# A change to a kernel

A Trainium2 kernel in raw Bass. Each change is traced through the code before it is run; then its result is given, and at the end why.

## The inputs

From the reference program:

~~~python
D_MODEL = 1024
BATCH = 1
SEQ = 256
DEPTH = 2
ATTN_HEADS = 8
HEAD_DIM = 64
ATTN_WIDTH = ATTN_HEADS * HEAD_DIM
LRU_BLOCKS = 8
LRU_BLOCK_W = 64
LRU_WIDTH = LRU_BLOCKS * LRU_BLOCK_W
MIX_WIDTH = ATTN_WIDTH + LRU_WIDTH
IN_COLS = 3 * ATTN_WIDTH + 2 * LRU_WIDTH
DILATED_PAIRS = ((128, 1), (512, 4), (2048, 16))
Q_BLOCK = 128
ROT_DIM = HEAD_DIM // 4
ROPE_THETA = 500000.0
ATTN_SCALE = 1.0 / math.sqrt(HEAD_DIM)
NEG_INF = -1e30
CONV_W = 4
LRU_C = 8.0
D_FF = 3584
N_EXPERTS = 8
TOP_K = 2
N_DENSE = (DEPTH + 1) // 2
N_MOE = DEPTH // 2
RMS_EPS = 1e-6
kernel_name = "hymba_dilated_rglru_moe_trunk"
_drawn_inputs = setup_inputs
def setup_inputs(seed: int = 0) -> dict:
    key = jax.random.key(seed)
    ks = jax.random.split(key, 26)
    f32 = jnp.float32
    def nrm(k, shape, fan_in):
        return jax.random.normal(k, shape, f32) * (fan_in ** -0.5)
    def gain(k, shape):
        return 1.0 + 0.02 * jax.random.normal(k, shape, f32)
    x = jax.random.normal(ks[0], (BATCH, SEQ, D_MODEL), f32)
    offset = jax.random.randint(ks[1], (BATCH, 1), 0, 4096, dtype=jnp.int32)
    positions = (offset + jnp.arange(SEQ, dtype=jnp.int32)[None, :]).astype(jnp.int32)
    u = jax.random.uniform(ks[2], (DEPTH, LRU_WIDTH), f32, 0.9, 0.999)
    a0 = u ** (1.0 / LRU_C)
    lru_lambda = jnp.log(a0) - jnp.log1p(-a0)
    return {
        "x": x,
        "positions": positions,
        "pre_mix_g": gain(ks[3], (DEPTH, D_MODEL)),
        "w_in": nrm(ks[4], (DEPTH, D_MODEL, IN_COLS), D_MODEL),
        "conv_w": nrm(ks[5], (DEPTH, CONV_W, LRU_WIDTH), CONV_W),
        "conv_b": 0.02 * jax.random.normal(ks[6], (DEPTH, LRU_WIDTH), f32),
        "w_rgate": nrm(ks[7], (DEPTH, LRU_BLOCKS, LRU_BLOCK_W, LRU_BLOCK_W), LRU_BLOCK_W),
        "b_rgate": 0.02 * jax.random.normal(ks[8], (DEPTH, LRU_WIDTH), f32),
        "w_igate": nrm(ks[9], (DEPTH, LRU_BLOCKS, LRU_BLOCK_W, LRU_BLOCK_W), LRU_BLOCK_W),
        "b_igate": 0.02 * jax.random.normal(ks[10], (DEPTH, LRU_WIDTH), f32),
        "lru_lambda": lru_lambda,
        "attn_out_g": gain(ks[11], (DEPTH, ATTN_WIDTH)),
        "lru_out_g": gain(ks[12], (DEPTH, LRU_WIDTH)),
        "w_out": nrm(ks[13], (DEPTH, MIX_WIDTH, D_MODEL), MIX_WIDTH),
        "post_mix_g": gain(ks[14], (DEPTH, D_MODEL)),
        "pre_ffn_g": gain(ks[15], (DEPTH, D_MODEL)),
        "post_ffn_g": gain(ks[16], (DEPTH, D_MODEL)),
        "dense_w_gate": nrm(ks[17], (N_DENSE, D_MODEL, D_FF), D_MODEL),
        "dense_w_up": nrm(ks[18], (N_DENSE, D_MODEL, D_FF), D_MODEL),
        "dense_w_down": nrm(ks[19], (N_DENSE, D_FF, D_MODEL), D_FF),
        "router_w": nrm(ks[20], (N_MOE, D_MODEL, N_EXPERTS), D_MODEL),
        "moe_w_gate": nrm(ks[21], (N_MOE, N_EXPERTS, D_MODEL, D_FF), D_MODEL),
        "moe_w_up": nrm(ks[22], (N_MOE, N_EXPERTS, D_MODEL, D_FF), D_MODEL),
        "moe_w_down": nrm(ks[23], (N_MOE, N_EXPERTS, D_FF, D_MODEL), D_FF),
    }
def setup_inputs(seed=0):
    import zlib
    import numpy as np
    out = dict(_drawn_inputs(seed))
    spreads = {}
    factors = {'b_rgate': 8.0, 'b_igate': 8.0}
    for name, (base, spread) in spreads.items():
        noise = np.random.default_rng([zlib.crc32(name.encode()), seed]).standard_normal(out[name].shape)
        drawn = base * np.exp(spread * noise) if base else spread * noise
        out[name] = __import__('jax').numpy.asarray(drawn.astype(out[name].dtype))
    for name, factor in factors.items():
        out[name] = (out[name] * factor).astype(out[name].dtype)
    return out
~~~

## The kernel

This version passes the check below. Parts that the changes do not touch are left out, as marked.

~~~python
from contextlib import ExitStack
import math
import numpy as np
import concourse.bass as bass
from concourse import mybir
F32 = mybir.dt.float32
F32R = mybir.dt.float32r
I32 = mybir.dt.int32
ALU = mybir.AluOpType
ACT = mybir.ActivationFunctionType
AX_X = mybir.AxisListType.X
P = 128
T = 256
TT = T // P
D = 1024
DK = D // P
LAYERS = 2
HEADS, DH = 8, 64
AW = HEADS * DH
LW = 512
LJ = LW // P
# ... lines 22 to 26 left out
EPS = 1e-6
# ... lines 28 to 63 left out
for _l in range(LAYERS):
# ... lines 65 to 71 left out
PARAM_COLS = [("conv_w", LAYERS * LJ * TAPS),
              ("conv_b", LAYERS * LJ), ("b_rgate", LAYERS * LJ), ("b_igate", LAYERS * LJ),
              ("lru_lambda", LAYERS * LJ), ("attn_out_g", LAYERS * LJ), ("lru_out_g", LAYERS * LJ),
# ... lines 75 to 78 left out
def columns(table):
    at, out = 0, {}
    for name, n in table:
# ... lines 82 to 108 left out
PRE_MIX, ATTN, POST_MIX, PRE_FFN, POST_FFN = range(5)
def stat(layer, which, tt):
    return (layer * 5 + which) * TT + tt
def build(nc, x, positions, consts, params, gains, gate_blocks, in_units, out_units,
          dense_gate, dense_up, dense_down, moe_gate, moe_up, moe_down, out):
    with ExitStack() as ctx:
        def sb(name, shape, dt=F32):
            return ctx.enter_context(nc.sbuf_tensor(name, shape, dt))
        def sem(name):
            return ctx.enter_context(nc.semaphore(name))
# ... lines 119 to 121 left out
        xs = sb("xs", [P, TT, D])
        hn = sb("hn", [P, TT, D])
        hT_both = sb("hT_both", [P, DK, 2, T], F32R)
        gain = sb("gain", [P, 2, D])
        q_lo0 = sb("q_lo0", [P, 2, T], F32R)
        k_lo0 = sb("k_lo0", [P, 2, T], F32R)
        qk = sb("qk", [P, TT, 2 * AW])
# ... lines 129 to 136 left out
        ones = sb("ones", [P, P])
        con = sb("con", [P, NCON])
        par = sb("par", [P, NPAR])
        rw_hi = sb("rw_hi", [P, DK, EXPERTS], F32R)
        rw_lo = sb("rw_lo", [P, DK, EXPERTS], F32R)
        pos_i = sb("pos_i", [P, TT], I32)
        small = sb("small", [P, 4, TT, HALF])
        cs = sb("cs", [P, 2, TT, HALF])
        sp = sb("sp", [P, 4, LAYERS * LJ])
        negmax = sb("negmax", [P, 2, TT])
# ... lines 147 to 155 stand in the diff
        epsR = sb("epsR", [P, LAYERS, TT])
        eps = sb("eps", [P, 1])
        lg = sb("lg", [P, 6, TT, EXPERTS])
        top = sb("top", [P, 6, TT])
        mask_te = sb("mask_te", [P, TT, EXPERTS])
        slot = sb("slot", [P, TT, EXPERTS])
        cnt = sb("cnt", [P, EXPERTS])
        cand = sb("cand", [P, 3, NCAND])
        is_cand = sb("is_cand", [P, NEXTRA, NCAND])
        cand_work = sb("cand_work", [P, NEXTRA, NCAND])
# ... lines 166 to 178 left out
        v_at = hn[:, :, 0:AW]
        o_at = hn[:, :, AW:2 * AW]
        rot_at = hn[:, :, AW:AW + 4 * HEADS * HALF].rearrange("p t (a h d) -> p t a h d", a=4, d=HALF)
# ... lines 182 to 203 left out
        def cc(name, a=None, b=None):
            lo, hi = CON[name]
            return con[:, lo + (a or 0):(lo + b) if b is not None else hi]
# ... lines 207 to 210 left out
        x_loaded = [sem(f"x_loaded{i}") for i in range(TT)]
        consts_loaded = sem("consts_loaded")
        params_loaded = sem("params_loaded")
        pos_loaded = sem("pos_loaded")
        pre_gain_loaded = sem("pre_gain_loaded")
        gain_loaded = sem("gain_loaded")
        blocks_loaded = [sem(f"blocks_loaded{i}") for i in range(2)]
        unit_loaded = [sem(f"unit_loaded{i}") for i in range(RING)]
        hi_ready = sem("hi_ready")
        lo_ready = sem("lo_ready")
# ... lines 221 to 228 stand in the diff
        hT_ready = sem("hT_ready")
        angles_ready = sem("angles_ready")
        cs_ready = sem("cs_ready")
        explam_ready = sem("explam_ready")
        sp_ready = sem("sp_ready")
        rw_hi_ready = sem("rw_hi_ready")
        u_evac = sem("u_evac")
        conv_ready = sem("conv_ready")
        gelu_ready = sem("gelu_ready")
        gates_mm = sem("gates_mm")
# ... lines 239 to 245 left out
        msR_ready = sem("msR_ready")
        epsR_ready = sem("epsR_ready")
        sqrtR_ready = sem("sqrtR_ready")
# ... lines 249 to 309 left out
        x_rows = nc.dram_tensor("x_rows", ((NITEM + 1) * C, D), F32, kind="Internal").ap()
        y_rows = nc.dram_tensor("y_rows", (NITEM * C, D), F32, kind="Internal").ap()
# ... lines 312 to 315 left out
        def _(sync):
# ... lines 317 to 346 left out
            with sync.If(extras > 0):
                with sync.Fori(0, extras) as j:
                    expert = sync.value_load(extra_i[0:1, bass.ds(j + 1, 1)], min_val=0, max_val=EXPERTS - 1)
                    item_loads(j + (EXPERTS - 1), expert)
            item_loads(extras + (EXPERTS - 1), EXPERTS - 1, final=True)
            for o in range(2 * TT):
                tt, d = o // 2, slice((o % 2) * 512, (o % 2 + 1) * 512)
                sync.wait_ge(out_ready, o + 1)
                sync.dma_start(out[tt][:, d], xs[:, tt, d]).then_inc(stored, 16)
            sync.wait_ge(stored, 16 * 2 * TT)
# ... lines 357 to 382 stand in the diff
                        pool.wait_ge(y_stored, 32)
                        pool.wait_ge(dest_ready, 1)
                        for j in range(2):
                            for tt in range(TT):
                                pool.indirect_dma_start(
                                    out=x_rows, out_offset=bass.IndirectOffsetOnAxis(ap=dest_i[:, j, tt:tt + 1], axis=0),
                                    in_=hn[:, tt, :], in_offset=None).then_inc(scattered, 16)
                        pool.wait_ge(y_all, 1)
                        for tt in range(TT):
# ... lines 392 to 397 left out
        def _(pe):
# ... lines 399 to 405 left out
                for _ in range(n):
                    pe.matmul(ps[bank], ones[:, :], ones[:, :].unsqueeze(1).to_broadcast([P, 4, P]),
                              start=True, stop=True)
            def half_at(h):
                return w_hi[:, h % AHEAD, :], w_lo[:, h % AHEAD, :]
            def cols(w, lo, n, width):
                return lambda k: tuple(v[:, k * width + lo:k * width + lo + n] for v in w)
            def hT(k, a=0, b=T):
                return hT_hi[:, k, a:b], hT_lo[:, k, a:b]
# ... lines 415 to 421 stand in the diff
                for tt in range(TT):
                    if n > 0 and tt == 1:
                        warm(1, 2)
                    for b, bank in enumerate(NORM_BANKS):
                        if b % 2 == 0:
                            pe.wait_ge(hn_ready, 2 * (TT * n + tt) + b // 2 + 1)
                        for k in (2 * b, 2 * b + 1):
                            mm = pe.transpose(ps[bank][:, (k % 2) * T + tt * P:(k % 2) * T + tt * P + P],
                                              hn[:, tt, k * P:(k + 1) * P], ident)
# ... lines 431 to 433 left out
            def norm_wait(layer, which, s):
                pe.wait_ge(hT_ready, 4 * (2 * layer + (which == PRE_FFN)) + 2 * (s + 1))
            def channels(n, bank, layer=None):
                for s in range(2):
                    if layer is not None:
                        norm_wait(layer, PRE_MIX, s)
# ... lines 440 to 456 left out
            def last_rows(n, stationary):
                pe.wait_ge(lo_ready, 2 * n + 2)
                for tt in range(TT):
                    for s in range(2):
                        for half in range(2):
                            w = cols(half_at(2 * n + s), half * 512, 512, D)(0)
# ... lines 463 to 467 left out
            def mixer(layer):
                first = PRE_AT[("in", layer, 0)]
                norm_transposes(layer, PRE_MIX)
# ... lines 471 to 489 left out
                def turn_heads(half, bank):
                    pe.wait_ge(rot_ready, TT * (2 * layer + half + 1))
                    pe.wait_ge(qk_evac, 2 * layer + half + 1)
                    for t in range(4):
                        for tt in range(TT):
                            mm = pe.transpose(ps[bank + t // 2][:, (t % 2) * T + tt * P:(t % 2) * T + tt * P + P],
                                              qk[:, tt, half * AW + t * P:half * AW + (t + 1) * P], ident)
# ... lines 497 to 517 left out
                pe.wait_ge(msR_ready, layer + 1)
                turn_heads(1, 6)
                def scores(h):
# ... lines 521 to 525 left out
                    for i in range(2):
                        rows, half, t = slice(i * DH, (i + 1) * DH), h // 4, h // 2
                        pair.append([(q_hi[rows, t, :], q_lo[half][rows, t % 2, :]),
                                     (k_hi[rows, t, :], k_lo[half][rows, t % 2, :])])
# ... lines 530 to 556 left out
                def project(n, s, k, tiles=range(TT)):
                    if 0 in tiles:
                        pe.wait_ge(lo_ready, 2 * n + s + 1)
                    for tt in tiles:
                        for half in range(2):
                            w = cols(half_at(2 * n + s), half * 512, 512, D)(0)
# ... lines 563 to 592 left out
                for b in range(2):
                    for k in (2 * b, 2 * b + 1):
                        for tt in range(TT):
                            mm = pe.transpose(ps[b][:, (k % 2) * T + tt * P:(k % 2) * T + tt * P + P],
                                              o_at[:, tt, k * P:(k + 1) * P], ident)
# ... lines 598 to 604 left out
            def dense():
                norm_transposes(0, PRE_FFN)
                for n, (kind, c) in enumerate(DENSE_UNITS):
# ... lines 608 to 620 left out
                    for s in range(2):
                        if (kind, c) == ("gate", 0):
                            norm_wait(0, PRE_FFN, s)
                        pe.wait_ge(lo_ready, 2 * n + s + 1)
                        if kind == "down":
                            f = FPC * (c % 2) + s
                            for tt in range(TT):
                                a = (act_hi[:, f, tt * P:(tt + 1) * P], act_lo[:, f, tt * P:(tt + 1) * P])
                                for half in range(2):
                                    w = cols(half_at(2 * n + s), half * 512, 512, D)(0)
# ... lines 631 to 645 left out
            norm_transposes(1, PRE_FFN)
            for k in range(DK):
                if k % 4 == 0:
                    norm_wait(1, PRE_FFN, k // 4)
# ... lines 650 to 684 left out
            def expert_item(item, final):
# ... lines 686 to 690 left out
                for n, (kind, c, i) in enumerate(EXPERT_UNITS):
# ... lines 692 to 708 left out
                    if final and (kind, c, i) == ("down", ENC - 1, 1):
                        h = 2 * (NPRE + n)
                        pe.wait_ge(lo_ready, item * (2 * NEU) + (h + 2))
                        for half in range(2):
                            for s in range(2):
                                f, at = 2 + s, slice((c % 2) * P, (c % 2 + 1) * P)
                                mm = product(ps[4 + half], (act_hi[:, f, at], act_lo[:, f, at]),
                                             cols(half_at(h + s), half * 512, 512, D)(0), start=False, stop=(s == 1))
# ... lines 717 to 720 left out
                    for s in range(2):
                        h = 2 * (NPRE + n) + s
                        pe.wait_ge(lo_ready, item * (2 * NEU) + (h + 1))
                        if kind == "down":
                            f = 2 * i + s
                            a = (act_hi[:, f, (c % 2) * P:(c % 2 + 1) * P], act_lo[:, f, (c % 2) * P:(c % 2 + 1) * P])
                            for half in range(2):
                                w = cols(half_at(h), half * 512, 512, D)(0)
# ... lines 729 to 740 left out
            pe.wait_ge(pick_gT_ready, 1)
            pe.wait_ge(ye0_ready, 1)
            for o, bank in enumerate(COMB_BANKS):
                half, tt = o // 2, o % 2
                if o == 2:
                    pe.wait_ge(ye1_ready, 1)
                pe.matmul(ps[bank], pick_gT[:, tt * P:(tt + 1) * P],
                          ye[:, half * 512:(half + 1) * 512], start=True, stop=True).then_inc(comb_ready, 1)
        @block.scalar
        def _(act):
# ... lines 751 to 757 stand in the diff
                    act.dma_start(blocks[h * 64:(h + 1) * 64, :, :, h * 64:(h + 1) * 64],
                                  gate_blocks[layer, h]).then_inc(blocks_loaded[h], 16)
                load_post_gain(2 * layer)
            def load_post_gain(n):
                act.wait_ge(x_updated, TT * n)
                act.dma_start(gain[:, 1, :], gains[LAYERS * 2 + n:LAYERS * 2 + n + 1]
                              .partition_broadcast(P)).then_inc(gain_loaded, 16)
            def load_pre_gain(n):
                act.wait_ge(hn_ready, 2 * TT * n)
                act.dma_start(gain[:, 0, :], gains[n:n + 1].partition_broadcast(P)).then_inc(pre_gain_loaded, 16)
            split_next = [0]
            def split_hi(h, item=None):
                n = h // 2
                loaded, done = 16 * (n // RING + 1), h - AHEAD + 1
                if item is not None:
                    loaded, done = item * (16 * NEU // RING) + loaded, item * (2 * NEU) + done
                if h % 2 == 0:
                    act.wait_ge(unit_loaded[n % RING], loaded)
                if h >= AHEAD:
                    act.wait_ge(half_done, done)
                act.activation(w_hi[:, h % AHEAD, :], ring[:, n % RING, (h % 2) * HCOLS:(h % 2 + 1) * HCOLS],
                               ACT.Copy).then_inc(hi_ready, 1)
            def keep_up(units, halves=AHEAD):
# ... lines 781 to 791 stand in the diff
                    if s == 0:
                        act.wait_ge(x_loaded[tt], 16)
                    else:
                        act.wait_ge(x_updated, TT * (s - 1) + tt + 1)
                    sumsq(stat(layer, which, tt), xs[:, tt, :])
            def tokens_of(tt):
                return psum[:, 2 + 2 * tt:4 + 2 * tt, :].rearrange("p a b -> p (a b)")
            def norm_hi(layer, which):
                n = 2 * layer + (which == PRE_FFN)
                for b, bank in enumerate(NORM_BANKS):
                    if n == 0 and b == 2:
                        keep_up(0, 1)
                    act.wait_ge(norm_tr, 4 * n + b + 1)
                    act.activation(hT_hi[:, 2 * b:2 * b + 2, :], ps[bank].rearrange("p (a t) -> p a t", a=2),
                                   ACT.Copy).then_inc(hT_hi_ready, 1)
            def small_functions():
                act.wait_ge(params_loaded, 16)
                a, b = PAR["router_w"]
                act.activation(rw_hi[:, :, :], par[:, a:b].rearrange("p (k e) -> p k e", k=DK),
                               ACT.Copy).then_inc(rw_hi_ready, 1)
                act.wait_ge(angles_ready, 1)
# ... lines 813 to 818 stand in the diff
                norm_hi(layer, PRE_MIX)
                keep_up(first)
                if layer == 0:
                    small_functions()
                load_layer(layer)
                load_pre_gain(2 * layer + 1)
                for i in range(2):
                    act.wait_ge(half_done, 2 * (first + i + 1))
                    act.activation(u_pad[:, 2 * i:2 * i + 2, TAPS - 1:], psum[:, 2 * i:2 * i + 2, 0:T],
                                   ACT.Copy).then_inc(u_evac, 1)
# ... lines 829 to 837 left out
                for j in range(LJ):
                    act.wait_ge(gates_mm, LJ * layer + j + 1)
                    bank = ps[j]
                    act.activation(lru_a[:, j, :], bank[:, 0:T], ACT.Sigmoid, bias=pc("b_rgate", layer * LJ + j))
                    act.activation(lru_b[:, j, :], bank[:, T:2 * T], ACT.Sigmoid,
                                   bias=pc("b_igate", layer * LJ + j)).then_inc(sigmoids, 1)
                act.wait_ge(sigmoids, LJ * (layer + 1))
                for j in range(LJ):
                    act.activation(lru_d[:, j, :], lru_a[:, j, :], ACT.Exp,
                                   scale=sp[:, 2, layer * LJ + j:layer * LJ + j + 1]).then_inc(decay_ready, 1)
                act.wait_ge(decay_ready, LJ * (layer + 1))
                for j in range(LJ):
                    act.activation(lru_a[:, j, :], lru_a[:, j, :], ACT.Tanh,
                                   scale=sp[:, 3, layer * LJ + j:layer * LJ + j + 1]).then_inc(tanh_ready, 1)
                keep_up(first + 5)
                act.wait_ge(tanh_ready, LJ * (layer + 1))
                act.activation(lru_a[:, :, :], lru_a[:, :, :], ACT.Sqrt).then_inc(sqrt_ready, 1)
# ... lines 855 to 871 left out
                for h in range(HEADS):
                    act.wait_ge(masked_ready, HEADS * layer + h + 1)
                    for tt, c in enumerate((slice(0, P), slice(P, 3 * P))):
                        ins = act.activation(probs[:, h % 2, c], masked[:, h % 2, c], ACT.Exp, scale=-1.0,
                                             bias=negmax[:, h % 2, tt:tt + 1], accum_out=den[:, h, tt:tt + 1])
                    ins.then_inc(probs_ready, 1)
                    if h == 1:
                        keep_up(first + 8, AHEAD + 1)
                    if h == 2:
                        values_out(1)
                        for j in range(LJ):
                            ins = act.activation(hT_hi[:, LJ + j, :], lru_y[:, j, :], ACT.Identity,
                                                 scale=pc("lru_out_g", layer * LJ + j))
                        ins.then_inc(mixR_hi, 1)
                    if h == 3:
                        keep_up(first + 9)
                    if h == 4:
# ... lines 889 to 897 stand in the diff
                    for k in (2 * b, 2 * b + 1):
                        ins = act.activation(hT_hi[:, k, :], ps[b][:, (k % 2) * T:(k % 2 + 1) * T], ACT.Identity,
                                             scale=pc("attn_out_g", layer * LJ + k))
                    ins.then_inc(mixA_hi, 1)
# ... lines 902 to 910 stand in the diff
                if layer + 1 < LAYERS:
                    load_pre_gain(2 * layer + 2)
                keep_up(first + 14)
            mixer(0)
            n0 = PRE_AT[("gate", 0, 0)]
            for n, (kind, c) in enumerate(DENSE_UNITS):
                if (kind, c) == ("gate", 2):
                    act.wait_ge(rows_zero, 1)
                    act.dma_start(x_rows.rearrange("(m c) d -> c m d", c=C),
                                  flat(lru_g).unsqueeze(1).to_broadcast([P, NITEM + 1, D])).then_inc(y_stored, 16)
                    act.dma_start(y_rows[(EXPERTS - 1) * C:, :].rearrange("(m c) d -> c m d", c=C),
                                  flat(lru_g).unsqueeze(1).to_broadcast([P, NEXTRA + 1, D])).then_inc(y_stored, 16)
# ... lines 923 to 930 left out
                                   ACT.Copy).then_inc(up_copied, 1)
                if n + 1 < len(DENSE_UNITS):
                    keep_up(n0 + n + 1)
                if kind == "gate":
                    act.wait_ge(gate_summed, c + 1)
                    act.activation(silu[:, c % 2, :].rearrange("p (f t) -> p f t", f=FPC), gate_sum,
                                   ACT.Silu).then_inc(silu_ready, 1)
                if kind == "up":
                    act.wait_ge(prod_ready, c + 1)
# ... lines 940 to 945 stand in the diff
            sumsq(stat(0, POST_FFN, 1), tokens_of(1))
            sumsq_x(1, PRE_MIX)
            mixer(1)
            act.wait_ge(top_diff, 1)
            act.activation(top[:, 3, :], top[:, 2, :], ACT.Exp).then_inc(exp_diff, 1)
            def tok_hi(first):
                for b, bank in enumerate((7, 3)):
                    act.wait_ge(gathered, first + (b + 1))
                    act.activation(hT_hi[:, 4 * b:4 * b + 4, 0:C], ps[bank].rearrange("p (k c) -> p k c", k=4),
# ... lines 955 to 958 left out
            def expert_item(item, final):
# ... lines 960 to 963 left out
                for n, (kind, c, i) in enumerate(EXPERT_UNITS):
# ... lines 965 to 971 left out
                    if final and (kind, c, i) == ("gate", 1, 0):
                        act.wait_ge(y_stored, item * 16 + 32)
                        act.activation(ssq[:, 0:1], eps[:, :], ACT.Copy).then_inc(y_all, 1)
# ... lines 975 to 985 left out
                            act.wait_ge(y_stored, item * 16 + 32)
                            act.activation(ye, psum[:, 4:6, :].rearrange("p a b -> p (a b)"),
                                           ACT.Copy).then_inc(ye_ready, 1)
                            act.wait_ge(ye_ready, item + 1)
                            act.dma_start(y_items[item], ye).then_inc(y_stored, 16)
                    for s in range(2):
                        h = 2 * (NPRE + n) + s + AHEAD
                        if not final or h < 2 * (NPRE + NEU):
                            split_hi(h, item)
# ... lines 995 to 1000 stand in the diff
        @block.vector
        def _(dve):
            links = [0]
            def link(ins):
                links[0] += 1
                ins.then_inc(dve_chain, 1)
                dve.wait_ge(dve_chain, links[0])
            split_next = [0]
            def split_lo(h, item=None):
                ready = h + 1 if item is None else item * (2 * NEU) + (h + 1)
                dve.wait_ge(hi_ready, ready)
                dve.tensor_tensor(w_lo[:, h % AHEAD, :],
                                  ring[:, (h // 2) % RING, (h % 2) * HCOLS:(h % 2 + 1) * HCOLS],
                                  w_hi[:, h % AHEAD, :].bitcast(F32), ALU.subtract).then_inc(lo_ready, 1)
            def keep_up(units, halves=AHEAD):
                while split_next[0] < 2 * units + halves:
                    split_lo(split_next[0])
# ... lines 1018 to 1026 stand in the diff
                dve.wait_ge(consts_loaded, 16)
                link(dve.tensor_copy(top[:, 0, :], pos_i[:, :]))
                for tt in range(TT):
                    link(dve.tensor_scalar(small[:, 0, tt, :], cc("inv_freq"), top[:, 0, tt:tt + 1], None, ALU.mult))
                magic = 12582912.0
                link(dve.tensor_scalar(small[:, 1, :, :], small[:, 0, :, :], 1.0 / (2 * math.pi), None, ALU.mult))
                link(dve.tensor_scalar(small[:, 1, :, :], small[:, 1, :, :], magic, None, ALU.add))
                link(dve.tensor_scalar(small[:, 1, :, :], small[:, 1, :, :], magic, None, ALU.subtract))
                c1 = 6.28125
                c2 = 0.0019350051879882812
                c3 = 2 * math.pi - c1 - c2
                for c in (c1, c2, c3):
                    link(dve.scalar_tensor_tensor(out=small[:, 0, :, :], in0=small[:, 1, :, :], scalar=-c,
                                                  in1=small[:, 0, :, :], op0=ALU.mult, op1=ALU.add))
                lim = 3.1415925
                link(dve.tensor_scalar(small[:, 2, :, :], small[:, 0, :, :], -lim, lim, ALU.max, ALU.min))
                link(dve.tensor_scalar(small[:, 0, :, :], small[:, 0, :, :], math.pi / 2, None, ALU.add))
                link(dve.tensor_scalar(small[:, 1, :, :], small[:, 0, :, :], math.pi, -2 * math.pi, ALU.is_gt, ALU.mult))
                link(dve.tensor_tensor(small[:, 0, :, :], small[:, 0, :, :], small[:, 1, :, :], ALU.add))
# ... lines 1046 to 1057 left out
            def softplus():
                dve.wait_ge(explam_ready, 2)
                link(dve.tensor_scalar(sp[:, 0, :], sp[:, 1, :], 2.0, None, ALU.add))
                link(dve.reciprocal(sp[:, 0, :], sp[:, 0, :]))
                link(dve.tensor_tensor(sp[:, 0, :], sp[:, 0, :], sp[:, 1, :], ALU.mult))
                link(dve.tensor_tensor(sp[:, 1, :], sp[:, 0, :], sp[:, 0, :], ALU.mult))
                link(dve.tensor_scalar(sp[:, 2, :], sp[:, 1, :], 1.0 / 17, None, ALU.mult))
                for m in (15, 13, 11, 9, 7, 5, 3):
                    link(dve.scalar_tensor_tensor(out=sp[:, 2, :], in0=sp[:, 2, :], scalar=1.0 / m, in1=sp[:, 1, :],
                                                  op0=ALU.add, op1=ALU.mult))
                link(dve.scalar_tensor_tensor(out=sp[:, 2, :], in0=sp[:, 2, :], scalar=1.0, in1=sp[:, 0, :],
                                              op0=ALU.add, op1=ALU.mult))
                link(dve.tensor_scalar(sp[:, 1, :], lam, -1.0, 0.0, ALU.mult, ALU.max))
                link(dve.tensor_scalar(sp[:, 1, :], sp[:, 1, :], 4.0, None, ALU.mult))
# ... lines 1072 to 1083 stand in the diff
                for b, bank in enumerate(NORM_BANKS):
                    if n == 0 and b == 2:
                        keep_up(0, 1)
                    dve.wait_ge(hT_hi_ready, 4 * n + b + 1)
                    minus(hT_lo[:, 2 * b:2 * b + 2, :], ps[bank].rearrange("p (a t) -> p a t", a=2),
                          hT_hi[:, 2 * b:2 * b + 2, :]).then_inc(hT_ready, 1)
            def post_norm(layer, which, src):
                dve.wait_ge(gain_loaded, 16 * (2 * layer + (which == POST_FFN) + 1))
                for tt in range(TT):
                    r = stat(layer, which, tt)
# ... lines 1094 to 1100 stand in the diff
                return psum[:, 2 + 2 * tt:4 + 2 * tt, :].rearrange("p a b -> p (a b)")
            def rotate(layer, half, tt):
                heads = qk[:, tt, half * AW:(half + 1) * AW].rearrange("p (h d) -> p h d", d=DH)
                rot = rot_at[:, tt, :, :, :]
                t1, t2 = heads[:, :, 0:HALF], heads[:, :, HALF:ROT]
                sin = cs[:, 0, tt, :].unsqueeze(1).to_broadcast([P, HEADS, HALF])
                cos = cs[:, 1, tt, :].unsqueeze(1).to_broadcast([P, HEADS, HALF])
                if half + tt > 0:
                    dve.wait_ge(rot_ready, TT * (2 * layer + half) + tt)
                dve.tensor_tensor(rot[:, 0, :, :], t1, cos, ALU.mult)
# ... lines 1111 to 1114 left out
                dve.tensor_tensor(t2, rot[:, 2, :, :], rot[:, 3, :, :], ALU.add).then_inc(rot_ready, 1)
            def mixer(layer):
                first = PRE_AT[("in", layer, 0)]
                normalise(layer, PRE_MIX)
# ... lines 1119 to 1126 left out
                for j in range(LJ):
                    dve.wait_ge(u_evac, 2 * layer + j // 2 + 1)
                    w = [pc("conv_w", (layer * LJ + j) * TAPS + t) for t in range(TAPS)]
                    link(dve.tensor_scalar(lru_y[:, j, :], u_pad[:, j, 0:T], w[0], pc("conv_b", layer * LJ + j),
                                           ALU.mult, ALU.add))
                    for t in range(1, TAPS):
                        ins = dve.scalar_tensor_tensor(out=lru_y[:, j, :], in0=u_pad[:, j, t:t + T], scalar=w[t],
                                                       in1=lru_y[:, j, :], op0=ALU.mult, op1=ALU.add)
# ... lines 1135 to 1144 left out
                link(dve.scalar_tensor_tensor(out=flat(lru_b), in0=flat(lru_d), scalar=1.0, in1=flat(lru_b),
                                              op0=ALU.add, op1=ALU.mult))
                keep_up(first + 5)
                def heads_in(half):
                    dve.wait_ge(half_done, 2 * (first + 6 + 2 * half))
                    dve.tensor_copy(qk[:, :, half * AW:(half + 1) * AW],
# ... lines 1151 to 1160 left out
                for j in range(LJ):
                    ins = dve.tensor_tensor_scan(lru_a[:, j, :], lru_d[:, j, :], lru_b[:, j, :], 0.0,
                                                 ALU.mult, ALU.add)
# ... lines 1164 to 1176 left out
                dve.tensor_scalar(msR[:, :], sums[:, :, 0], 1.0 / LW, EPS, ALU.mult, ALU.add).then_inc(msR_ready, 1)
                dve.wait_ge(msR_ready, layer + 1)
                dve.tensor_scalar(epsR[:, layer, :], msR[:, :], EPS, None, ALU.mult).then_inc(epsR_ready, 1)
# ... lines 1180 to 1182 left out
                def mask_head(h):
# ... lines 1184 to 1187 left out
                    for tt, c, of_mask in ((0, slice(0, P), cc("mask", P, T)), (1, slice(P, 3 * P), cc("mask"))):
                        ins = dve.tensor_tensor_reduce(masked[:, h % 2, c], bank[:, c], of_mask, -SCALE, -3 * SCALE * NEG,
                                                       ALU.add, ALU.min, negmax[:, h % 2, tt:tt + 1])
# ... lines 1191 to 1217 left out
                        keep_up(first + 9, AHEAD + 1)
                    if h == 6:
                        keep_up(first + 10)
                dve.wait_ge(probs_ready, HEADS * (layer + 1))
                link(dve.reciprocal(rden[:, :, :], den[:, :, :]))
                dve.wait_ge(pv_done, HEADS * (layer + 1))
                for tt in range(TT):
                    dve.tensor_tensor(o_at[:, tt, :].rearrange("p (h d) -> p h d", d=DH),
                                      ps[6 + tt].rearrange("p (h d) -> p h d", d=DH),
                                      rden[:, :, tt:tt + 1].to_broadcast([P, HEADS, DH]),
# ... lines 1228 to 1234 stand in the diff
                                      ALU.mult, ALU.mult).then_inc(on_ready, 1)
                keep_up(first + 11)
                for b in range(2):
                    dve.wait_ge(mixA_hi, 2 * layer + b + 1)
                    for k in (2 * b, 2 * b + 1):
                        ins = dve.scalar_tensor_tensor(out=hT_lo[:, k, :], in0=ps[b][:, (k % 2) * T:(k % 2 + 1) * T],
                                                       scalar=pc("attn_out_g", layer * LJ + k),
                                                       in1=hT_hi[:, k, :].bitcast(F32),
                                                       op0=ALU.mult, op1=ALU.subtract)
                    ins.then_inc(mixA_ready, 1)
                keep_up(first + 12)
                keep_up(first + 13)
                post_norm(layer, POST_MIX, from_banks)
                dve.wait_ge(x_updated, TT * (2 * layer + 1))
                normalise(layer, PRE_FFN)
# ... lines 1250 to 1252 left out
            for n, (kind, c) in enumerate(DENSE_UNITS):
                if kind == "gate":
                    dve.wait_ge(gate_copied, c + 1)
                    dve.tensor_tensor(gate_sum, gate_sum, psum[:, 0:2, 0:T], ALU.add).then_inc(gate_summed, 1)
                if kind == "up":
                    two = [v[:, c % 2, :].rearrange("p (f t) -> p f t", f=FPC) for v in (prod, silu)]
                    dve.wait_ge(up_copied, c + 1)
                    link(dve.tensor_tensor(two[0], two[0], psum[:, 6:8, 0:T], ALU.add))
# ... lines 1261 to 1268 left out
            post_norm(0, POST_FFN, from_banks)
# ... lines 1270 to 1285 left out
            link(dve.scalar_tensor_tensor(out=lg[:, 2, :, :], in0=lg[:, 1, :, :], scalar=NEG, in1=lg[:, 0, :, :],
                                          op0=ALU.mult, op1=ALU.add))
            one_hot(lg[:, 2, :, :], 1, lg[:, 3, :, :])
            dve.tensor_tensor(mask_te[:, :, :], lg[:, 1, :, :], lg[:, 3, :, :], ALU.add).then_inc(mask_ready, 1)
# ... lines 1290 to 1295 left out
            link(dve.tensor_scalar(slot[:, :, :], slot[:, :, :], -1.0, None, ALU.add))
# ... lines 1297 to 1309 left out
            link(dve.tensor_tensor_scan(cand[:, 1, :], ones[:, 0:NCAND], cand[:, 0, :], 0.0, ALU.mult, ALU.add))
# ... lines 1311 to 1317 left out
            link(dve.tensor_reduce(extra_f[:, 1:], cand_work[:, :, :], AX_X, ALU.add))
            dve.tensor_copy(extra_i[:, :], extra_f[:, :]).then_inc(routed, 1)
            per_token = [P, TT, EXPERTS]
            link(dve.scalar_tensor_tensor(out=row_gap[:, :], in0=cand[:, 2, :], scalar=float(C), in1=cc("row_gap"),
                                          op0=ALU.mult, op1=ALU.add))
            link(dve.tensor_scalar(last_off[:, :], cc("last"), extra_f[:, 0:1], None, ALU.mult))
            dve.tensor_tensor(row_at[:, :], cc("row0"), last_off[:, :], ALU.add)
# ... lines 1325 to 1328 left out
            link(dve.tensor_tensor(row_f[:, :, :], row_f[:, :, :], slot[:, :, :], ALU.add))
            link(dve.tensor_tensor(row_f[:, :, :], row_f[:, :, :], row_at[:, :].unsqueeze(1).to_broadcast(per_token),
                                   ALU.add))
            dve.tensor_tensor(lg[:, 4, :, :], lg[:, 1, :, :], row_f[:, :, :], ALU.mult)
            link(dve.tensor_tensor(lg[:, 5, :, :], lg[:, 3, :, :], row_f[:, :, :], ALU.mult))
            link(dve.tensor_reduce(dest_f[:, :, :], lg[:, 4:6, :, :], AX_X, ALU.add))
            dve.tensor_copy(dest_i[:, :, :], dest_f[:, :, :]).then_inc(dest_ready, 1)
            dve.wait_ge(exp_diff, 1)
            link(dve.tensor_scalar(top[:, 4, :], top[:, 3, :], 1.0, None, ALU.add))
            link(dve.reciprocal(pair_gate[:, 0, :], top[:, 4, :]))
# ... lines 1339 to 1369 left out
            def last_picks():
                dve.tensor_tensor(last_gate[:, 0, :], lg[:, 1, :, EXPERTS - 1], pair_gate[:, 0, :], ALU.mult)
                link(dve.tensor_tensor(last_gate[:, 1, :], lg[:, 3, :, EXPERTS - 1], pair_gate[:, 1, :], ALU.mult))
                link(dve.tensor_tensor(last_gate[:, 2, :], last_gate[:, 0, :], last_gate[:, 1, :], ALU.add))
# ... lines 1374 to 1377 left out
            def paired(tt):
                dve.wait_ge(y_gathered[tt], 16 * 2)
                link(dve.tensor_scalar(qk[:, tt, :], qk[:, tt, :], pair_gate[:, 0, tt:tt + 1], None, ALU.mult))
                dve.scalar_tensor_tensor(out=qk[:, tt, :], in0=hn[:, tt, :], scalar=pair_gate[:, 1, tt:tt + 1],
                                         in1=qk[:, tt, :], op0=ALU.mult, op1=ALU.add).then_inc(y_ready, 1)
# ... lines 1383 to 1385 left out
            dve.wait_ge(y_ready, TT)
            dve.wait_ge(gain_loaded, 16 * 2 * LAYERS)
            for o, bank in enumerate(COMB_BANKS):
                half, tt = o // 2, o % 2
                dst = qk[:, tt, half * 512:(half + 1) * 512]
                dve.wait_ge(comb_ready, o + 1)
                dve.tensor_tensor(dst, dst, ps[bank], ALU.add).then_inc(comb_added, 1)
                if half == 1:
                    dve.wait_ge(comb_added, o + 1)
# ... lines 1395 to 1401 stand in the diff
def kernel(**inputs):
    import concourse.bacc as bacc
    from concourse.bass_utils import run_bass_kernel_spmd
    a = {k: np.asarray(v) for k, v in inputs.items()}
    keep = np.ascontiguousarray
    def per_partition(v, pieces):
        return v.reshape(LAYERS, pieces, P).transpose(2, 0, 1).reshape(P, LAYERS * pieces)
    parts = {n: per_partition(a[n], LJ)
             for n, _ in PARAM_COLS if n not in ("conv_w", "router_w")}
    parts["conv_w"] = a["conv_w"].reshape(LAYERS, TAPS, LJ, P).transpose(3, 0, 2, 1).reshape(P, -1)
# ... lines 1412 to 1415 left out
    def rows_in_units(w):
        n, rows, _ = w.shape
        return keep(w.reshape(n, rows // 256, 2, P, D).transpose(0, 1, 3, 2, 4).reshape(n, rows // 256, P, UCOLS))
# ... lines 1419 to 1422 left out
    q_cols, k_cols = np.arange(AW).reshape(2, AW // 2), AW + np.arange(AW).reshape(2, AW // 2)
    halves = np.concatenate([q_cols[0], k_cols[0], q_cols[1], k_cols[1]])
    def gate_block(w):
        return w.reshape(LAYERS, LJ, 2, 64, 64).transpose(0, 2, 3, 1, 4)
    arrays = {
        "x": keep(a["x"].reshape(TT, P, D)),
# ... lines 1429 to 1431 left out
        "gains": keep(np.concatenate([np.stack([a["pre_mix_g"], a["pre_ffn_g"]], axis=1).reshape(2 * LAYERS, D),
                                      np.stack([a["post_mix_g"], a["post_ffn_g"]], axis=1).reshape(2 * LAYERS, D)])),
        "gate_blocks": keep(np.stack([gate_block(a["w_rgate"]), gate_block(a["w_igate"])], axis=3)),
        "in_units": keep(np.concatenate([columns_in_half_units(a["w_in"][:, :, halves]),
                                         columns_in_units(a["w_in"][:, :, 2 * AW:])], axis=1)),
# ... lines 1437 to 1447 left out
    args["out"] = nc.dram_tensor("out", (TT, P, D), F32, kind="ExternalOutput").ap()
    build(nc, **args)
    r = run_bass_kernel_spmd(nc, [arrays], core_ids=[0])
    return r.results[0]["out"].reshape(1, T, D)
~~~

## The check

Each version is built for the chip and then run in the instruction-level simulator with its race detector on. The run must end, and the outputs must be finite and agree with the reference within bounds. A version can fail by a data race, a semaphore race, a deadlock, NaN or inf, wrong values, a read of memory that it has not written, or a refusal by the build. The simulator fills memory that was never written with NaN and refuses most reads of bytes that still belong to an earlier tile. The race detector takes semaphore waits and drains, with what follows from them, as order. Queue order serves between TensorE's matmuls and transposes, except in the row-tile case below; on another engine it does not order a compute instruction's write after an earlier compute instruction's read, whatever the distance. It also counts as data races, when nothing orders them, two engines on one PSUM bank and 32-partition quadrant, reads included; two matmuls from different row tiles of one tiling mode into one bank and quadrant; and two Pool instructions in which different Q7 cores both read or both write the same 16 partitions, the cores being counted from each operand's start partition. A wait on an engine's compute instruction covers its earlier compute instructions. Most reads of SBUF or PSUM bytes last written under another tensor's name are refused, padding included.

## Change 1, to the kernel above

~~~diff
--- before.py
+++ after.py
@@ -147,9 +147,9 @@
         den = sb("den", [P, HEADS, TT])
         rden = sb("rden", [P, HEADS, TT])
         ssq = sb("ssq", [P, 10 * LAYERS])
-        ms = sb("ms", [P, 10 * LAYERS])
+        std = sb("std", [P, 10 * LAYERS])
+        table = sb("table", [P, 1])
         rstd = sb("rstd", [P, 10 * LAYERS])
-        mhalf = sb("mhalf", [P, 1])
         phalf = sb("phalf", [P, TT])
         msR = sb("msR", [P, TT])
         sqrtR = sb("sqrtR", [P, LAYERS, TT])
@@ -221,8 +221,7 @@
         half_done = sem("half_done")
         cleared = sem("cleared")
         sumsq_ready = sem("sumsq_ready")
-        pool_chain = sem("pool_chain")
-        rstd_ready = sem("rstd_ready")
+        std_ready = sem("std_ready")
         hn_ready = sem("hn_ready")
         norm_tr = sem("norm_tr")
         hT_hi_ready = sem("hT_hi_ready")
@@ -357,26 +356,11 @@
         @block.gpsimd
         def _(pool):
             pool.memset(phalf[:, :], 0.5)
-            pool.memset(mhalf[:, :], -0.5).then_inc(pool_chain, 1)
-            n = 1
             for layer in range(LAYERS):
-                for which in (PRE_MIX, ATTN, POST_MIX, PRE_FFN, POST_FFN):
-                    width = AW if which == ATTN else D
-                    if which == ATTN:
-                        pool.wait_ge(msR_ready, layer + 1)
-                        pool.tensor_tensor(sqrtR[:, layer, :], msR[:, :], phalf[:, :], ALU.pow).then_inc(sqrtR_ready, 1)
-                    if which == POST_MIX:
-                        pool.wait_ge(epsR_ready, layer + 1)
-                    for tt in range(TT):
-                        r = stat(layer, which, tt)
-                        pool.wait_ge(sumsq_ready, r + 1)
-                        floor = epsR[:, layer, tt:tt + 1] if which == POST_MIX else EPS
-                        pool.tensor_scalar(ms[:, r:r + 1], ssq[:, r:r + 1], 1.0 / width, floor,
-                                           ALU.mult, ALU.add).then_inc(pool_chain, 1)
-                        n += 1
-                        pool.wait_ge(pool_chain, n)
-                        pool.tensor_tensor(rstd[:, r:r + 1], ms[:, r:r + 1], mhalf[:, :],
-                                           ALU.pow).then_inc(rstd_ready, 1)
+                pool.wait_ge(msR_ready, layer + 1)
+                pool.tensor_tensor(sqrtR[:, layer, :], msR[:, :], phalf[:, :], ALU.pow).then_inc(sqrtR_ready, 1)
+                for which in (PRE_FFN,):
+                    pool.wait_ge(std_ready, stat(layer, which, TT))
                     if (layer, which) == (0, PRE_FFN):
                         pool.memset(flat(lru_g), 0.0).then_inc(rows_zero, 1)
                     if (layer, which) == (1, PRE_FFN):
@@ -415,7 +399,7 @@
             def norm_transposes(layer, which):
                 n = 2 * layer + (which == PRE_FFN)
                 if n == 0:
-                    pe.wait_ge(cleared, 1)
+                    pe.wait_ge(cleared, 2)
                 warm(5, 0)
                 if n == 0:
                     pe.wait_ge(consts_loaded, 16)
@@ -751,7 +735,7 @@
             act.dma_start(pos_i[:, :], positions).then_inc(pos_loaded, 16)
             def load_layer(layer):
                 if layer == 0:
-                    act.wait_ge(cleared, 2)
+                    act.wait_ge(cleared, 3)
                 else:
                     act.wait_ge(gates_mm, LJ * layer)
                 for h in range(2):
@@ -781,11 +765,16 @@
                 while split_next[0] < 2 * units + halves:
                     split_hi(split_next[0])
                     split_next[0] += 1
-            def sumsq(r, rows):
+            def sumsq(r, rows, scale=1.0 / D, floor=None):
                 if r >= 1:
                     act.wait_ge(sumsq_ready, r)
                 act.activation(junk[:, 0:rows.free_size()], rows, ACT.Square,
                                accum_out=ssq[:, r:r + 1]).then_inc(sumsq_ready, 1)
+                act.wait_ge(sumsq_ready, r + 1)
+                act.activation(std[:, r:r + 1], ssq[:, r:r + 1], ACT.Sqrt, scale=scale,
+                               bias=eps[:, :] if floor is None else floor).then_inc(std_ready, 1)
+            def load_sqrt():
+                act.activation(table[:, :], eps[:, :], ACT.Sqrt)
             def sumsq_x(layer, which):
                 for tt in range(TT):
                     s = 2 * layer + (which == PRE_FFN)
@@ -813,6 +802,7 @@
                 act.activation(cs[:, :, :, :], small[:, 2:4, :, :], ACT.Sin).then_inc(cs_ready, 1)
                 act.wait_ge(explam_ready, 1)
                 act.activation(sp[:, 1, :], sp[:, 0, :], ACT.Exp, scale=-1.0).then_inc(explam_ready, 1)
+            act.wait_ge(cleared, 1)
             sumsq_x(0, PRE_MIX)
             def mixer(layer):
                 first = PRE_AT[("in", layer, 0)]
@@ -889,9 +879,10 @@
                         keep_up(first + 9, AHEAD + 1)
                     if h == 5:
                         keep_up(first + 10)
+                load_sqrt()
                 for tt in range(TT):
                     act.wait_ge(o_ready, TT * layer + tt + 1)
-                    sumsq(stat(layer, ATTN, tt), o_at[:, tt, :])
+                    sumsq(stat(layer, ATTN, tt), o_at[:, tt, :], 1.0 / AW)
                 keep_up(first + 11)
                 for b in range(2):
                     act.wait_ge(o_tr, 2 * layer + b + 1)
@@ -902,9 +893,10 @@
                 keep_up(first + 12)
                 keep_up(first + 13)
                 act.wait_ge(tile0_done, 2 * layer + 1)
-                sumsq(stat(layer, POST_MIX, 0), tokens_of(0))
+                act.wait_ge(epsR_ready, layer + 1)
+                sumsq(stat(layer, POST_MIX, 0), tokens_of(0), floor=epsR[:, layer, 0:1])
                 act.wait_ge(half_done, 2 * (first + 14))
-                sumsq(stat(layer, POST_MIX, 1), tokens_of(1))
+                sumsq(stat(layer, POST_MIX, 1), tokens_of(1), floor=epsR[:, layer, 1:2])
                 sumsq_x(layer, PRE_FFN)
                 norm_hi(layer, PRE_FFN)
                 load_post_gain(2 * layer + 1)
@@ -940,6 +932,7 @@
                     act.activation(act_hi[:, FPC * (c % 2):FPC * (c % 2 + 1), :],
                                    prod[:, c % 2, :].rearrange("p (f t) -> p f t", f=FPC),
                                    ACT.Copy).then_inc(act_hi_ready, 1)
+            load_sqrt()
             act.wait_ge(tile0_done, 2)
             sumsq(stat(0, POST_FFN, 0), tokens_of(0))
             act.wait_ge(half_done, 2 * (n0 + len(DENSE_UNITS)))
@@ -995,6 +988,7 @@
             with act.Fori(0, extras + (EXPERTS - 1)) as item:
                 expert_item(item, False)
             expert_item(extras + (EXPERTS - 1), True)
+            load_sqrt()
             for tt in range(TT):
                 act.wait_ge(comb_added, TT + tt + 1)
                 sumsq(stat(1, POST_FFN, tt), qk[:, tt, :])
@@ -1018,9 +1012,9 @@
                     split_next[0] += 1
             def minus(dst, value, hi):
                 return dve.tensor_tensor(dst, value, hi.bitcast(F32), ALU.subtract)
+            dve.memset(eps[:, :], EPS).then_inc(cleared, 1)
             dve.memset(ones[:, :], 1.0).then_inc(cleared, 1)
             dve.memset(blocks[:, :, :, :], 0.0).then_inc(cleared, 1)
-            dve.memset(eps[:, :], EPS)
             link(dve.memset(u_pad[:, :, 0:TAPS - 1], 0.0))
             def angles():
                 dve.wait_ge(pos_loaded, 16)
@@ -1072,12 +1066,15 @@
                 link(dve.scalar_tensor_tensor(out=sp[:, 3, :], in0=sp[:, 2, :], scalar=8.0, in1=sp[:, 1, :],
                                               op0=ALU.mult, op1=ALU.add))
                 dve.tensor_scalar(sp[:, 2, :], sp[:, 3, :], -2.0, None, ALU.mult).then_inc(sp_ready, 1)
+            def factor(r):
+                dve.wait_ge(std_ready, r + 1)
+                link(dve.reciprocal(rstd[:, r:r + 1], std[:, r:r + 1]))
             def normalise(layer, which):
                 n = 2 * layer + (which == PRE_FFN)
                 dve.wait_ge(pre_gain_loaded, 16 * (n + 1))
                 for tt in range(TT):
                     r = stat(layer, which, tt)
-                    dve.wait_ge(rstd_ready, r + 1)
+                    factor(r)
                     for d in (slice(0, D // 2), slice(D // 2, D)):
                         dve.scalar_tensor_tensor(out=hn[:, tt, d], in0=xs[:, tt, d], scalar=rstd[:, r:r + 1],
                                                  in1=gain[:, 0, d], op0=ALU.mult, op1=ALU.mult).then_inc(hn_ready, 1)
@@ -1094,7 +1091,7 @@
                     if src is from_banks:
                         dve.wait_ge(sumsq_ready, r + 1)
                     link(dve.tensor_tensor(hn[:, tt, :], src(tt), gain[:, 1, :], ALU.mult))
-                    dve.wait_ge(rstd_ready, r + 1)
+                    factor(r)
                     dve.scalar_tensor_tensor(out=xs[:, tt, :], in0=hn[:, tt, :], scalar=rstd[:, r:r + 1],
                                              in1=xs[:, tt, :], op0=ALU.mult, op1=ALU.add).then_inc(x_updated, 1)
             def from_banks(tt):
@@ -1228,7 +1225,7 @@
                                       ALU.mult).then_inc(o_ready, 1)
                 for tt in range(TT):
                     r = stat(layer, ATTN, tt)
-                    dve.wait_ge(rstd_ready, r + 1)
+                    factor(r)
                     if tt == 0:
                         dve.wait_ge(sqrtR_ready, layer + 1)
                     dve.tensor_scalar(o_at[:, tt, :], o_at[:, tt, :], rstd[:, r:r + 1], sqrtR[:, layer, tt:tt + 1],
@@ -1395,7 +1392,7 @@
                     link(dve.tensor_tensor(hn[:, tt, :], qk[:, tt, :], gain[:, 1, :], ALU.mult))
             for tt in range(TT):
                 r = stat(1, POST_FFN, tt)
-                dve.wait_ge(rstd_ready, r + 1)
+                factor(r)
                 for d in (slice(0, 512), slice(512, D)):
                     dve.scalar_tensor_tensor(out=xs[:, tt, d], in0=hn[:, tt, d], scalar=rstd[:, r:r + 1],
                                              in1=xs[:, tt, d], op0=ALU.mult, op1=ALU.add).then_inc(out_ready, 1)
~~~

### Trace

1. The diff, hunk by hunk.
- Buffers: `ms` and `mhalf` go; `std` [P,20] and `table` [P,1] come. `phalf` stays.
- Semaphores: `pool_chain` and `rstd_ready` go; `std_ready` comes.
- Pool: the `mhalf` memset with its increment, and all `ms`/`rstd` work, go. What remains is the `phalf` memset, the `sqrtR` pow and the row work behind `std_ready`.
- PE: `cleared` 1 becomes 2. ACT `load_layer`: 2 becomes 3.
- ACT `sumsq`: a wait on its own Square, then a Sqrt into `std`. `load_sqrt` writes `table` in three places.
- ACT start: `act.wait_ge(cleared, 1)`.
- ATTN passes 1/AW; POST_MIX passes `epsR` after an `epsR_ready` wait.
- DVE: the `eps` memset moves first and increments `cleared`; `factor(r)` waits on `std_ready` and links a reciprocal into `rstd`, at four uses.

2. `cleared`. DVE issues `eps`, `ones`, `blocks` as increments 1, 2, 3 from one in-order engine. ACT's first Sqrt reads `eps` after 1, PE's `warm` reads `ones` after 2, and the block DMAs overwrite `blocks` after 3. Each threshold matches the memset it needs, and no other engine increments it in the printed lines. DVE's memsets precede any DVE wait, so ACT cannot be stuck there.

3. `std_ready` numbering. `stat` gives PRE_MIX 0,1; ATTN 2,3; POST_MIX 4,5; PRE_FFN 6,7; POST_FFN 8,9; layer 1 adds 10. ACT's calls run 0,1 before `mixer(0)`, then 2,3, 4,5, 6,7 inside it, 8,9 after dense, 10,11 by `sumsq_x(1, PRE_MIX)`, 12 to 17 in `mixer(1)`, and 18,19 at the end. Each adds one, so `r + 1` names exactly the Sqrt for column r. Only ACT increments it. The last wait, 20, is reached.

4. ACT's own chain. For r=0 the Square writes `ssq[:, 0:1]`, `sumsq_ready` becomes 1, the wait for 1 passes, and the Sqrt reads it. For r=1 the entry wait is 1 and the Square makes 2. At r=19 the waits are 19 and 20. `junk` is rewritten only after the previous Square is complete. Does the later `ssq[:, 0:1]` write for `y_all` race with the Sqrt that read the column? The wait for `sumsq_ready` 2 names a Square issued after that Sqrt, and a wait on an engine's compute instruction covers its earlier compute instructions, so it is ordered.

5. `table`. It is written and never read. Between layer 0's ATTN preload and the dense one lie sumsq waits on later ACT instructions, and likewise before the layer 1 and final ones. Its repeated writes are therefore ordered.

6. `epsR`. DVE writes `epsR[:, layer, :]` and increments `epsR_ready`, long before the attention heads. ACT's `act.wait_ge(epsR_ready, layer + 1)` precedes both POST_MIX biases, each a [P,1] column. A per-partition pointer bias is a legal ACTIVATE operand. Can DVE be waiting for those Sqrts before writing `epsR`? No: the DVE line comes before `factor(2)`.

7. Values. The old code took (ssq/width + floor) to the power -0.5. The new code takes sqrt(ssq*scale + bias) and a reciprocal: the same expression, with 1/512 at ATTN and 1/1024 elsewhere, and `epsR` as the POST_MIX floor. Arguments are positive. The Trainium skill, on ScalarE activation LUTs, measures Sqrt at 58 ULP over [1,2), with a loose design budget; that is a relative error near 7e-6. The check's bounds are not printed, but nothing gross appears.

8. `factor`. The reciprocal is linked, so the scalar read of `rstd` that follows has a completion wait. Columns are distinct. At ATTN, `o_at` is rewritten after the Sqrt following the Square that read it. In `post_norm`, `xs` is rewritten behind `std_ready` too, and the `sumsq_ready` wait before `src(tt)` keeps ACT and DVE off one bank. No order once given by `rstd_ready` between ACT and DVE is lost.

9. Pool's row work. `pool.wait_ge(std_ready, stat(layer, which, TT))` is 8 for layer 0 and 18 for layer 1. At 8, ACT has passed its `x_updated` waits, so DVE has finished the post-mix update; `lru_g`'s mixer uses precede it. At layer 1 the scatter still waits on `y_stored` and `dest_ready`. These gates are no weaker than before.

10. `msR`. Pool reads it for layer 0; DVE rewrites it in layer 1. DVE's `dve.wait_ge(sqrtR_ready, layer + 1)` in layer 0 covers that read.

11. `phalf`, and the waits removed around it. Before, Pool issued `memset(phalf)`, then `memset(mhalf)` with `pool_chain` 1, then the PRE_MIX tensor_scalar with `pool_chain` 2, then `pool.wait_ge(pool_chain, n)` with n=2. That wait covered the earlier `phalf` write before the ATTN pow. Now Pool runs:
`pool.memset(phalf[:, :], 0.5)`
`pool.wait_ge(msR_ready, layer + 1)`
`pool.tensor_tensor(sqrtR[:, layer, :], msR[:, :], phalf[:, :], ALU.pow)`.
The memset carries no increment. Does the `msR_ready` wait imply its completion? That increment is DVE's. For DVE to reach it, any Pool semaphore would have to have been waited for first, but Pool's first increment of all is `sqrtR_ready` 1, on the pow itself. No chain of waits can lead back to the memset.

12. Does Pool queue order close step 11? The Trainium skill's GPSIMD engine page says completion does not hold back the next Pool instruction. Its measured stale read concerns partitions another core wrote, and here both operands start at partition 0, so each core reads what it wrote itself; stale bytes on silicon are not shown. The check, however, counts semaphore waits and drains as order, and between compute instructions grants queue order to TensorE alone. The pow is also the very next Pool engine instruction after the memset, with no instruction between whose completion is awaited. The write and the read of `phalf` therefore have no recognised order.

13. Weighing. The counts, the new operands and the DVE/ACT orders close. One item remains: `phalf`, written without a semaphore and read by the next Pool instruction, its only covering wait removed with `pool_chain`. It is present on every schedule in layer 0. The doubt is whether the detector accepts same-engine, same-core read-after-write on Pool by queue order, which the printed rule does not grant. The forecast is a data race on `phalf`.

Verdict before the run: it fails with a data race (chance of passing: 40 in 100).

### Result

The version failed with a data race.

~~~text
RaceCondition: Single-core race (core 0)
READ(phalf) without proper synchronization with prior op WRITE(phalf) which is Pool instruction #5, but this READ is only synchronized with Pool instructions through #4.
Prior Instruction I-896 :  PL Memset out=[dt.float32@phalf_set:[[2, 128], [1, 2]]] mode=Const constant=1056964608 
Current Instruction I-898 :  PL TensorTensor wait:S[msR_ready]>=1 out=[dt.float32@sqrtR_set:[[4, 128], [1, 2]]] in=[dt.float32@msR_set:[[2, 128], [1, 2]], dt.float32@phalf_set:[[2, 128], [1, 2]]] op=AluOpType.pow  update:S[sqrtR_ready]++1
~~~

## Trying a fix

Steps 11 and 12 name this fault: the `phalf` memset (I-896, Pool #5) lacks an awaited completion before the pow (I-898), whose order reaches only Pool #4. DVE issuing the memset makes the existing `msR_ready` wait cover it, without another semaphore.

~~~diff
--- before.py
+++ after.py
@@ -356,5 +356,4 @@
         @block.gpsimd
         def _(pool):
-            pool.memset(phalf[:, :], 0.5)
             for layer in range(LAYERS):
                 pool.wait_ge(msR_ready, layer + 1)
@@ -1016,4 +1015,5 @@
             dve.memset(ones[:, :], 1.0).then_inc(cleared, 1)
             dve.memset(blocks[:, :, :, :], 0.0).then_inc(cleared, 1)
+            dve.memset(phalf[:, :], 0.5)
             link(dve.memset(u_pad[:, :, 0:TAPS - 1], 0.0))
             def angles():
~~~

DVE writes `phalf` before the linked `u_pad` memset, and so before the instruction that raises `msR_ready`. Both Pool pows wait for that semaphore, so both reads are ordered. No semaphore count changes and no storage is added. The remaining risk is a second fault behind the first: order lost in a left-out line with the old Pool waits, or the accuracy of the ScalarE square root. The printed waits on `std_ready`, `cleared` and `epsR_ready` close. Chance of passing: 85 in 100.

The patched version passed the check.

The run confirms that the data race on `phalf` is gone and that nothing hidden behind it fails the check; the patched version was not run on a chip. The patch cures the fault: the constant now comes from DVE, before the existing linked wait on the `u_pad` memset and before `msR_ready`. It adds no wait and gives up only Pool as the engine of that memset.

## Why change 1 failed

The deciding rule is the check's: waits and drains, with what follows from them, count as order, and between compute instructions queue order serves only for TensorE's matmuls and transposes, the row-tile case excepted. A Pool write therefore needs an awaited completion or a drain before a Pool read too.

Before the change the order came from Pool's waits on `pool_chain`, and also from DVE's wait on `rstd_ready` ahead of `msR_ready`. On a chip harm is unclear: the stale read that the Trainium skill's GPSIMD engine page reports concerns partitions another core wrote.

The trace in hindsight. Steps 11 and 12 decided it, and both hold on the point that no completion wait leads back to the memset. Step 13 left open whether the detector accepts Pool queue order for a write then a read; the first run settles that it does not. One statement is false: step 13 calls the `pool_chain` wait the only covering one. In the original DVE also waited on Pool's `rstd_ready` in `normalise(layer, PRE_MIX)` before it raised `msR_ready`, so the pow's own `msR_ready` wait covered `phalf` too, and the change removed that order as well. Step 9's "`lru_g`'s mixer uses precede it" rests on left-out lines. The patched version keeps every other part of the change, so the `std_ready` counts (8 and 18 on Pool, 20 last), the `cleared` thresholds and the values of step 7 pass in the simulator.

To carry over. When a change deletes Pool work together with its semaphore waits, list every earlier Pool write those waits also covered, constants set by memset included, and check that each surviving reader, on Pool or another engine, is still ordered after the write by a wait or a drain, directly or through a chain of waits.
